# A change to a kernel

A Trainium2 kernel in raw Bass. Each change is traced through the code before it is run; then its result is given, and at the end why.

## The inputs

From the reference program:

~~~python
D_MODEL = 1024
BATCH = 1
SEQ = 256
DEPTH = 1
N_MIXERS = 4
HEAD_DIM = 64
N_Q_HEADS = D_MODEL // HEAD_DIM
N_KV_HEADS = 4
GQA_GROUP = N_Q_HEADS // N_KV_HEADS
ATTN_Q_DIM = N_Q_HEADS * HEAD_DIM
ATTN_KV_DIM = N_KV_HEADS * HEAD_DIM
ATTN_IN_DIM = ATTN_Q_DIM + 2 * ATTN_KV_DIM
SWA_WINDOW = 128
SWA_BLOCK = 128
MOBA_BLOCK = 256
MOBA_TOP_K = 3
MOBA_Q_CHUNK = 64
GLA_HEADS = 4
GLA_KEY_DIM = D_MODEL // (2 * GLA_HEADS)
GLA_VAL_DIM = D_MODEL // GLA_HEADS
GLA_GATE_RANK = 16
GLA_GATE_TEMP = 16.0
GLA_IN_DIM = 2 * GLA_HEADS * GLA_KEY_DIM + 2 * GLA_HEADS * GLA_VAL_DIM + GLA_GATE_RANK
HGRN_EXPAND = 128
HGRN_HEADS = D_MODEL // HGRN_EXPAND
HGRN_KEY_DIM = HGRN_EXPAND
HGRN_VAL_DIM = D_MODEL // HGRN_HEADS
HGRN_IN_DIM = 4 * D_MODEL
LIN_CHUNK = 64
D_FF = ((8 * D_MODEL + 3 * 256 - 1) // (3 * 256)) * 256
RMS_EPS = 1e-6
DEPTH_2 = 2
N_EVEN = (DEPTH_2 + 1) // 2
N_ODD = DEPTH_2 // 2
A_WIDTH = D_MODEL // 2
A_HEADS = 4
A_HEAD_DIM = A_WIDTH // A_HEADS
C_NOPE = 64
def setup_inputs(seed=0):
    out = dict(first_inputs(seed))
    for name, value in second_inputs(seed + 1).items():
        if name != "x":
            out[name + "_2"] = value
    return out
def setup_inputs(seed=0):
    import zlib
    import numpy as np
    out = dict(_drawn_inputs(seed))
    spreads = {}
    factors = {'norm_mix': 3.932,
     'norm_ffn': 3.049,
     'ab_norm_2': 3.131,
     'ab_head_g_2': 8.0,
     'ab_v_g_2': 6.694,
     'ab_bs_2': 6.406,
     'c_norm_2': 8.0,
     'c_q_g_2': 8.0,
     'c_kv_g_2': 8.0,
     'ffn_norm_2': 2.67,
     'final_norm_2': 2.84}
    for name, (base, spread) in spreads.items():
        noise = np.random.default_rng([zlib.crc32(name.encode()), seed]).standard_normal(out[name].shape)
        drawn = base * np.exp(spread * noise) if base else spread * noise
        out[name] = __import__('jax').numpy.asarray(drawn.astype(out[name].dtype))
    for name, factor in factors.items():
        out[name] = (out[name] * factor).astype(out[name].dtype)
    return out
~~~

## The kernel

This version passes the check below. Parts that the changes do not touch are left out, as marked.

~~~python
import math
from contextlib import ExitStack
import concourse.bass as bass
from concourse import mybir
F32 = mybir.dt.float32
F32R = mybir.dt.float32r
I32 = mybir.dt.int32
ALU = mybir.AluOpType
ACT = mybir.ActivationFunctionType
AX = mybir.AxisListType.X
P = 128
SEQ = 256
NT = SEQ // P
DM = 1024
KT = DM // P
# ... lines 16 to 24 left out
AH, AD = 4, 128
AW = AH * AD
BG = 4
CONV = 5
CH, CN, CR, CV = 16, 64, 32, 64
# ... lines 30 to 32 left out
QUADS = CH // 4
PAIRS = CH // 2
SCALE = CD ** -0.5
HALF = CR // 2
ROPE_BASE = 10000.0
SLOTS = 4
SLOT = 2048
class Chunk:
    def __init__(self, index, slot, use, prev, shape):
        self.index, self.slot, self.use, self.prev, self.shape = index, slot, use, prev, shape
def weight_schedule():
    uses = {s: [] for s in range(SLOTS)}
    count = [0]
    cycle = list(range(SLOTS))
    at = [0]
    sched = {}
    def add(phase, shape, slot=None):
# ... lines 50 to 73 left out
    at[0] = 0
# ... lines 75 to 99 left out
def build(nc, t_in, out):
    sched, n_chunks, plain_slot = weight_schedule()
    order = [c for phase in sched.values() for c in phase]
    ctx = ExitStack()
    with ctx:
        def sb(name, shape, dt=F32):
            return ctx.enter_context(nc.sbuf_tensor(name, shape, dt))
        w_raw = [sb(f"w_raw{s}", [P, SLOT]) for s in range(SLOTS)]
        w_hi = [sb(f"w_hi{s}", [P, SLOT], F32R) for s in range(SLOTS)]
        w_lo = [sb(f"w_lo{s}", [P, SLOT], F32R) for s in range(SLOTS)]
        def view(ring, ch):
            k, n = ch.shape
            return ring[ch.slot][:, 0:k * n].rearrange("p (k n) -> p k n", k=k)
        x_res = sb("x_res", [P, NT, DM])
        x_norm = sb("x_norm", [P, NT, DM])
        xT = sb("xT", [P, KT, 2, NT, P], F32R)
        xT_hi = xT[:, :, 0].rearrange("p k t c -> p t k c")
        xT_lo = xT[:, :, 1].rearrange("p k t c -> p t k c")
        gain = sb("gain", [P, 2, DM])
# ... lines 119 to 125 stand in the diff
        gain_cols = sb("gain_cols", [P, KT])
        ARENA = 13700
        arena = sb("arena", [P, ARENA])
# ... lines 129 to 147 left out
        used = [0]
        def take(parts, *shape):
            n = math.prod(shape)
            a = arena[0:parts, used[0]:used[0] + n]
            used[0] += n
            assert used[0] <= ARENA, used[0]
            if len(shape) == 1:
                return a
            names = "abcd"[:len(shape)]
            return a.rearrange(f"p ({' '.join(names)}) -> p {' '.join(names)}",
                               **{names[i]: shape[i] for i in range(len(shape))})
# ... lines 159 to 162 left out
        used[0] = 0
# ... lines 164 to 179 left out
        used[0] = 0
        PADW = SEQ + CONV - 1
        ab_pad = take(P, 8, PADW)
        ab_cv = take(P, 8, SEQ)
        ab_v1 = take(P, NT, AH, AD + 1)
        ab_u = take(P, BG, SEQ)
# ... lines 186 to 189 left out
        ab_num = take(P, 2, AH, NT, AD + 1)
        ab_sq = take(P, NT * BG, P)
        ab_ss = take(P, 8)
# ... lines 193 to 210 left out
        used[0] = 5168
        both_gains = take(P, DM)
        used[0] = num_at
        ab_junk = take(P, NT, DM)
        used[0] = num_at
# ... lines 216 to 223 left out
        used[0] = 0
# ... lines 225 to 227 left out
        c_qr = take(P, QUADS, SEQ)
        c_kr = take(P, SEQ)
        c_cs = take(P, 2, SEQ)
# ... lines 231 to 241 left out
        c_r = take(P, NT)
        c_nm = take(P, PAIRS, 2, NT)
# ... lines 244 to 251 stand in the diff
        c_of = x_norm[:, 0, 512:1024]
        c_rdx = x_norm[:, 1, 0:512].rearrange("p (t h e) -> p t h e", t=NT, h=4)
        psum = ctx.enter_context(nc.psum_tensor("bank", [P, 8, 512], F32))
        bank = [psum[:, i] for i in range(8)]
        S = {n: ctx.enter_context(nc.semaphore(n)) for n in (
            "hi_done lo_done mm_done acc_done head_loaded head3_loaded head4_loaded xq0_loaded xq1_loaded xq2_loaded xq3_loaded head_hi head_lo x0_loaded x1_loaded sinks_loaded small_loaded ws_loaded pos_loaded "
            "gain_loaded cgain_loaded consts_ready dist_step "
            "resid_ready ssq_ready rstd_ready xn_ready t_psum xTh_ready xTl_ready "
# ... lines 260 to 275 stand in the diff
        ).split()}
        loaded = [ctx.enter_context(nc.semaphore(f"slot{s}_loaded")) for s in range(SLOTS)]
        block = ctx.enter_context(nc.Block())
# ... lines 279 to 285 stand in the diff
        LAT_COLS = (slice(0, QL), slice(QL, QL + KVL))
        LAT_TILES = (slice(0, 3), slice(3, 5))
        LAT_BANK = (1, 0, 3, 2)
        V_BANK = ((4, 6), (5, 4))
# ... lines 290 to 296 stand in the diff
        DEFERRED = (4, 6)
        UNSCALED = (2, 3, 4, 5, 6)
        rstd_turn = {nt: i + 1 for i, nt in enumerate(nt for nt in norm_order if nt[0] not in UNSCALED)}
# ... lines 300 to 441 left out
        def _(pool):
            chain = [0]
            def step(ins):
                chain[0] += 1
                ins.then_inc(S["pool_chain"], 1)
                pool.wait_ge(S["pool_chain"], chain[0])
            def load_gain(n):
                src = norm_gain[n].rearrange("(a d) -> a d", a=1).broadcast_to([P, DM])
# ... lines 450 to 466 left out
            pool.tensor_copy(swa_rb, rstd[:].unsqueeze(2).broadcast_to([P, NT, P])).then_inc(S["swa_rb_ready"], 1)
# ... lines 468 to 514 left out
            pool.dma_start(decay.rearrange("p h c -> p (h c)"),
                           rows.rearrange("(a h) c -> a (h c)", a=1).broadcast_to([P, AH * 2 * SEQ])).then_inc(S["rows_loaded"], 16)
# ... lines 517 to 523 left out
            def group_rstd(sumsq, ready, count=1, at=slice(0, 8)):
                pool.wait_ge(S[sumsq], count)
                step(pool.tensor_scalar(ab_ms[:, at], ab_ss[:, at], 1.0 / P, EPS, ALU.mult, ALU.add))
                pool.tensor_tensor(ab_rs[:, at], ab_ms[:, at], minus_half[:, at], ALU.pow).then_inc(S[ready], 1)
            masks(0)
# ... lines 529 to 534 stand in the diff
                group_rstd("h_sumsq", "h_rstd", p + 1, slice(4 * p, 4 * p + 4))
            next_gain(4)
            pool.dma_start(c_gain[:, 0:QL], t_in["c_q_g_2"].broadcast_to([P, QL])).then_inc(S["cgain_loaded"], 16)
            pool.dma_start(c_gain[:, QL:QL + KVL], t_in["c_kv_g_2"].broadcast_to([P, KVL])).then_inc(S["cgain_loaded"], 16)
# ... lines 539 to 555 left out
        def _(act):
            chain = [0]
            def step(ins):
                chain[0] += 1
                ins.then_inc(S["act_chain"], 1)
                act.wait_ge(S["act_chain"], chain[0])
# ... lines 562 to 576 left out
            def high_upto(index):
                while split[0] < min(index, n_chunks):
                    high(order[split[0]])
                    split[0] += 1
            def sum_squares(n, t, js=(0, 1)):
                for j in js:
                    if n == 0:
                        act.wait_ge(S[("x0_loaded", "x1_loaded")[t]], 16)
                    elif n == 3:
                        act.wait_ge(S["xn_ready"], xn_turn(2, t, j))
                        act.activation(squares[:, t, HALF_D[j]], x_res[:, t, HALF_D[j]], ACT.Square, scale=DM ** -0.5,
                                       accum_out=ab_ssq[:, t, j:j + 1]).then_inc(S["ssq_ready"], 1)
# ... lines 589 to 594 left out
                    act.activation(aside, x_res[:, t, HALF_D[j]], ACT.Square, scale=DM ** -0.5,
                                   accum_out=ssq[:, t, j:j + 1]).then_inc(S["ssq_ready"], 1)
# ... lines 597 to 640 left out
            def swa_probabilities(g, half):
                if half == 0:
                    act.wait_ge(S["swa_nmax"], g + 1)
                for j in (2 * half, 2 * half + 1):
                    h = 4 * g + j
                    for t, (a, b) in enumerate(SWA_PARTS):
                        p = swa_s[:, g % 3, j, a:b]
                        act.activation(p, p, ACT.Exp, bias=swa_nm[:, t, h:h + 1],
                                       accum_out=swa_sum[:, t, h:h + 1]).then_inc(S["swa_probs"], 1)
# ... lines 650 to 773 left out
            act.wait_ge(S["mm_done"], c[4].index + 1)
            act.activation(g_raw, bank[0][0:16, 0:SEQ], ACT.Identity, bias=gate_b[:]).then_inc(S["g_raw_ready"], 1)
            act.wait_ge(S["pads_ready"], 1)
            high_upto(c[8].index + 1)
            def pairs(i):
                return bank[AB_BANK[i]][:].rearrange("p (a b) -> p a b", a=2)
# ... lines 780 to 786 stand in the diff
                last.then_inc(S["conv_begun"], 1)
                if i == 0:
# ... lines 789 to 792 left out
            def gating_u(i):
                ch = c[9 + i]
                act.wait_ge(S["mm_done"], ch.index + 1)
                act.activation(ab_u[:, 2 * i:2 * i + 2, :], pairs(9 + i), ACT.Gelu_apprx_tanh).then_inc(S["u_ready"], 1)
            def output_gate(i):
                ch = c[11 + i]
                act.wait_ge(S["mm_done"], ch.index + 1)
                act.activation(ab_sig[:, 2 * i:2 * i + 2, :], pairs(11 + i), ACT.Sigmoid).then_inc(S["sig_ready"], 1)
# ... lines 801 to 806 left out
            def numerators(h):
                for d in range(2):
                    act.wait_ge(S["num_psum"], 2 * h + d + 1)
                    act.activation(ab_num[:, d, h], bank[4 + d][:, 0:2 * (AD + 1)].rearrange("p (t v) -> p t v", t=NT),
                                   ACT.Copy).then_inc(S["num_ready"], 1)
            def full_high(j):
                act.wait_ge(S["ab_full"], j + 1)
# ... lines 814 to 819 stand in the diff
            decay_weights(1)
            act.wait_ge(S["conv_ready"], 4)
# ... lines 822 to 845 stand in the diff
            def relu_square(f, ch, i, buf, it=0):
                act.wait_ge(S["mm_done"], ch.index + 1 + 4 * it)
# ... lines 848 to 851 left out
                act.activation(ff_hi[buf][:], ff_act[:], ACT.Square).then_inc(S["ff2_hi"], 1)
            def relu_square_of_sum(f, i, buf, it=0):
# ... lines 854 to 857 left out
                act.activation(ff_hi[buf][:], ff_act[:], ACT.Square).then_inc(S["ff2_hi"], 1)
# ... lines 859 to 905 left out
            def latent_high(i):
                act.wait_ge(S["c_t_psum"], i + 1)
                t, k, src = latent_psum(i)
                act.activation(xT_hi[:, t, k, :], src, ACT.Copy).then_inc(S["c_xh"], 1)
            def high_values(ch):
                act.wait_ge(loaded[ch.slot], 16 * (ch.use + 1))
                act.wait_ge(S["mm_done"], ch.prev + 1)
                act.activation(headed(value_part(w_hi, ch), CV), raw_values(ch), ACT.Copy).then_inc(S["c_vh"], 1)
            def high_keys(ch):
                act.activation(headed(nope_part(w_hi, ch), CN), raw_nope(ch), ACT.Copy).then_inc(S["hi_done"], 1)
                split[0] += 1
            def high_queries(ch):
                act.wait_ge(loaded[ch.slot], 16 * (ch.use + 1))
                act.wait_ge(S["mm_done"], ch.prev + 1)
                act.activation(headed(nope_part(w_hi, ch), CN), raw_nope(ch), ACT.Copy)
                act.activation(headed(rope_part(w_hi, ch), CR), raw_rope(ch), ACT.Copy).then_inc(S["hi_done"], 1)
                split[0] += 1
            def values(count, i, t):
                act.wait_ge(S["c_v_psum"], count)
                act.activation(c_v[:, t, i * 512:(i + 1) * 512], bank[V_BANK[i][t]][:], ACT.Copy).then_inc(S["c_v_ready"], 1)
            def query_tiles(n):
# ... lines 927 to 935 stand in the diff
            high_values(kv[0])
            latent_high(0)
# ... lines 938 to 945 left out
            act.activation(c_cs.rearrange("p a b -> p (a b)"), bank[1][:], ACT.Copy, scale=-SCALE).then_inc(S["c_cs_ready"], 1)
# ... lines 947 to 952 left out
            values(4, 1, 1)
            high_queries(q[2])
# ... lines 955 to 961 stand in the diff
            query_tiles(2)
            def probabilities(p):
                act.wait_ge(S["c_nmax"], p + 1)
                if p >= 2:
                    act.wait_ge(S["c_pt_psum"], p - 1)
                for e in range(2):
                    h = 2 * p + e
                    for t in range(NT):
                        at = slice(t * SEQ, (t + 1) * SEQ)
                        act.activation(c_p[:, p % 2, e, at], bank[score_bank(p, e)][:, at], ACT.Exp, scale=-1.0,
                                       bias=c_nm[:, p, e, t:t + 1], accum_out=c_sum[:, t, h:h + 1]).then_inc(S["c_probs"], 1)
            def denominators(n):
# ... lines 974 to 976 left out
                act.activation(c_R, bank[1][:], ACT.Copy).then_inc(S["c_R_ready"], 1)
            def output_high(n):
# ... lines 979 to 987 stand in the diff
                probabilities(2 * n)
                probabilities(2 * n + 1)
# ... lines 990 to 1004 left out
        def _(dve):
            chain = [0]
            def step(ins):
                chain[0] += 1
                ins.then_inc(S["dve_chain"], 1)
                dve.wait_ge(S["dve_chain"], chain[0])
# ... lines 1011 to 1023 left out
            def low_upto(index):
                while split[0] < min(index, n_chunks):
                    low(order[split[0]])
                    split[0] += 1
# ... lines 1028 to 1130 left out
            def head_low(ch, at, ready, count, done):
                dve.wait_ge(ready, count)
# ... lines 1133 to 1135 left out
            for q in range(4):
# ... lines 1137 to 1139 left out
                else:
                    head_low(c[0], slice(6, 8), S["hi_done"], 1, S["lo_done"])
            for i in (1, 2):
# ... lines 1143 to 1152 stand in the diff
            dve.wait_ge(S["mm_done"], c[1].index + 1)
            k_ps = bank[4][:].rearrange("p (f t) -> p f t", f=2)
# ... lines 1155 to 1161 left out
            def queries(i):
                dve.wait_ge(S["mm_done"], c[2 + i].index + 1)
                dve.scalar_tensor_tensor(out=swa_qT[:, 2 * i:2 * i + 2, :],
                                         in0=bank[(6, 7, 4, 5)[i]][:].rearrange("p (a b) -> p a b", a=2), scalar=HD ** -0.5,
                                         in1=swa_R.unsqueeze(1).broadcast_to([P, 2, SEQ]),
                                         op0=ALU.mult, op1=ALU.mult).then_inc(S["swa_q_ready"], 1)
# ... lines 1168 to 1180 left out
            def swa_maxima(g):
                hs = slice(4 * g, 4 * g + 4)
# ... lines 1183 to 1330 left out
            scaled(1, 1)
            transposed_low(2, 1)
# ... lines 1333 to 1339 stand in the diff
                    for f in (2 * i, 2 * i + 1):
                        ins = dve.scalar_tensor_tensor(out=ab_cv[:, f], in0=ab_pad[:, f, j:j + SEQ],
                                                       scalar=pcols[:, 8 * j + f:8 * j + f + 1], in1=ab_cv[:, f],
# ... lines 1343 to 1345 left out
                    else:
                        ins.then_inc(S["conv_ready"], 1)
# ... lines 1348 to 1371 left out
            dve.tensor_copy(ab_t.rearrange("p t k h -> p (t k h)"), bank[1][:, 0:32]).then_inc(S["g_cols_ready"], 1)
# ... lines 1373 to 1378 left out
            dve.tensor_reduce(ab_ss[:], ab_sq[:], axis=AX, op=ALU.add).then_inc(S["vb_sumsq"], 1)
            def weighted_scores(h):
                dve.wait_ge(S["st_psum"], h + 1)
                dve.wait_ge(S["e_ready"], 4 * (h + 1))
                b = bank[2 + h % 2]
                for d, src, at, n in ((0, 0, 0, SEQ), (0, SEQ + P, 2 * P, P), (1, 0, 0, P), (1, SEQ, P, SEQ)):
                    e = ab_e[:, h % 2, d, at:at + n]
                    last = dve.scalar_tensor_tensor(out=e, in0=b[:, src:src + n], scalar=AD ** -0.5, in1=e,
                                                    op0=ALU.mult, op1=ALU.mult)
                last.then_inc(S["w_ready"], 1)
            def full_low(j):
                dve.wait_ge(S["ab_hi"], j + 1)
                k = ab_slot[j]
# ... lines 1392 to 1418 stand in the diff
                for d in range(2):
                    den = ab_num[:, d, hs, :, AD]
                    last = dve.scalar_tensor_tensor(out=ab_dd[:, d, hs], in0=den, scalar=-1.0, in1=den,
                                                    op0=ALU.mult, op1=ALU.max)
                step(last)
                for d in range(2):
                    last = dve.tensor_tensor(ab_dd[:, d, hs], ab_dd[:, d, hs], ab_em[:, d, :, hs].rearrange("p t h -> p h t"),
                                             ALU.max)
                step(last)
                step(dve.reciprocal(ab_rd[:, :, hs], ab_dd[:, :, hs]))
                for d in range(2):
                    n = ab_num[:, d, hs, :, 0:AD]
# ... lines 1431 to 1440 stand in the diff
                rs = ab_rs[:, 4 * p:4 * p + 4].rearrange("p (h t) -> p h t", t=NT).unsqueeze(3).broadcast_to([P, 2, NT, AD])
                dve.tensor_tensor(sq[:, hs], ab_num[:, 0, hs, :, 0:AD], rs, ALU.mult).then_inc(S["hn_ready"], 1)
            def gated_outputs(p):
                dve.wait_ge(S["sig_ready"], p + 1)
                dve.wait_ge(S["hT_psum"], p + 1)
                for h in (2 * p, 2 * p + 1):
                    dve.scalar_tensor_tensor(out=ab_cv[:, 4 + h], in0=bank[2 + p][:, (h % 2) * SEQ:(h % 2) * SEQ + SEQ],
# ... lines 1448 to 1467 stand in the diff
            low_upto(o[0].index + 1 + SLOTS)
            dve.wait_ge(S["ab_r2_ready"], NT)
# ... lines 1470 to 1476 left out
            def up_sum(f, ch, i, it=0):
                dve.wait_ge(S["mm_done"], ch.index + 1 + 4 * it)
                dve.tensor_reduce(ff_g[:], main_and_cross(2 * (i % 2)), axis=AX, op=ALU.add).then_inc(S["ff2_sum"], 1)
# ... lines 1480 to 1533 left out
            def latent_low(i):
                dve.wait_ge(S["c_xh"], i + 1)
                t, k, src = latent_psum(i)
# ... lines 1537 to 1567 left out
            def key_tiles(i, m):
                if m == 0:
                    dve.wait_ge(S["c_k_psum"], i + 1)
                else:
                    dve.wait_ge(S["mm_done"], sched["c_ukv"][i].index + 1)
# ... lines 1573 to 1590 stand in the diff
            rope_key(0)
            low_values(0)
# ... lines 1593 to 1606 left out
            key_tiles(1, 0)
            key_tiles(1, 1)
# ... lines 1609 to 1616 stand in the diff
                dve.tensor_reduce(c_nm[:, p].rearrange("p e t -> p (e t)"), psum[:, b:b + 2].rearrange("p b (t k) -> p (b t) k", t=NT),
                                  axis=AX, op=ALU.min).then_inc(S["c_nmax"], 1)
            def reciprocals(n):
                dve.wait_ge(S["c_probs"], 8 * (n + 1))
                hs = slice(4 * n, 4 * n + 4)
                dve.reciprocal(c_rden[:, :, hs], c_sum[:, :, hs]).then_inc(S["c_rden_ready"], 1)
# ... lines 1623 to 1629 stand in the diff
            def output(n):
                dve.wait_ge(S["c_o_psum"], 2 * n + 2)
# ... lines 1632 to 1635 left out
            def output_low(n):
                dve.wait_ge(S["c_oh"], n + 1)
                k = slice(2 * n, 2 * n + 2)
                dve.tensor_tensor(xT_lo[:, :, k, :], features(c_of), xT_hi[:, :, k, :].bitcast(F32),
# ... lines 1640 to 1649 stand in the diff
                maxima(2 * n + 1)
                transposed_p(2 * n - 1)
# ... lines 1652 to 1672 left out
        def _(pe):
            def product(out, sh, sl, mh, ml, first, last):
                pe.matmul(out, sh, mh, start=first, stop=False)
                pe.matmul(out, sh, ml, start=False, stop=False)
                return pe.matmul(out, sl, mh, start=False, stop=last)
            def arrived(ch, it=0, stride=0):
                pe.wait_ge(S["lo_done"], ch.index + 1 + it * stride)
            def feature_major(ch, dst, between=None):
                hi, lo = view(w_hi, ch), view(w_lo, ch)
                n = ch.shape[1]
                for f in range(max(1, n // P)):
                    w = min(n, P)
                    o = dst[0:w, f * SEQ:(f + 1) * SEQ].rearrange("p (t c) -> p t c", t=NT)
                    if f == 1 and between:
                        between()
                    for k in range(KT):
                        if ch.index in (1, 2) and f == 0 and k == KT // 2:
                            arrived(ch)
                        last = product(o, hi[:, k, f * w:(f + 1) * w], lo[:, k, f * w:(f + 1) * w],
                                       xT_hi[:, :, k, :], xT_lo[:, :, k, :], k == 0, k == KT - 1)
                last.then_inc(S["mm_done"], 1)
            def feature_stacked(ch, b):
                hi, lo = view(w_hi, ch), view(w_lo, ch)
# ... lines 1696 to 1703 left out
            def token_major(ch, dst, kts=KT, k0=0, ts=(0, 1), tile0=None, low_count=None, at=()):
                hi, lo = view(w_hi, ch), view(w_lo, ch)
# ... lines 1706 to 1718 left out
            def accumulate(ch, stat_hi, stat_lo, first=False, end=False, ts=(0, 1), js=(0, 1), phase_end=False, norm=None,
                           done=(1, 1)):
                hi, lo = view(w_hi, ch), view(w_lo, ch)
# ... lines 1722 to 1733 left out
            def operand_out(ch, i, **more):
                arrived(ch)
                accumulate(ch, lambda t, k: xT_hi[:, t, 2 * i + k, :], lambda t, k: xT_lo[:, t, 2 * i + k, :], **more)
# ... lines 1737 to 1949 left out
            def projection(i):
                arrived(c[i])
                feature_major(c[i], bank[AB_BANK[i]])
            def plain_visit(i, t, low_count=None, at=()):
# ... lines 1954 to 1957 left out
                hi, lo = view(w_hi, c[i]), view(w_lo, c[i])
# ... lines 1959 to 1993 left out
            def scores_T(h):
                if h == 0:
                    pe.wait_ge(S["qk_ready"], 1)
                    pe.wait_ge(S["v1_ready"], 2)
                if h >= 2:
                    pe.wait_ge(S["w_ready"], h - 1)
                b = bank[2 + h % 2]
                q, k = ab_pad[:, h, 0:SEQ], ab_pad[:, AH + h, 0:SEQ]
                pe.matmul(b[:, 0:SEQ], k[:, 0:P], q, start=True, stop=True)
                pe.matmul(b[:, SEQ:2 * SEQ], k[:, P:SEQ], q, start=True, stop=True).then_inc(S["st_psum"], 1)
            def summed(h):
                pe.wait_ge(S["w_ready"], h + 1)
                for d in range(2):
                    if h == 0:
                        pe.wait_ge(S["v1_ready"], 2)
                    else:
                        pe.wait_ge(S["num_ready"], 2 * (h - 1) + d + 1)
                    b = bank[4 + d]
                    w = ab_e[:, h % 2, d]
                    blocks = ((0, ((0, 0),)), (1, ((0, P), (1, 2 * P)))) if d == 0 else ((0, ((0, 0), (1, P))), (1, ((1, 2 * P),)))
                    for t, srcs in blocks:
                        for m, (s, at) in enumerate(srcs):
                            last = pe.matmul(b[:, t * (AD + 1):(t + 1) * (AD + 1)], w[:, at:at + P], ab_v1[:, s, h, :],
                                             start=m == 0, stop=m == len(srcs) - 1)
                    last.then_inc(S["num_psum"], 1)
            def spatial_mixing():
                pe.wait_ge(S["ws_loaded"], 32)
                pe.wait_ge(S["vn_ready"], 1)
                pe.wait_ge(S["u_ready"], 2)
                for g in range(BG):
                    for n in range(NT):
                        at = (g % 2) * SEQ + n * P
# ... lines 2026 to 2045 stand in the diff
                    for t in range(NT):
# ... lines 2047 to 2065 stand in the diff
                operand_out(o[2], AB_OUT_ORDER[2], ts=(t,))
                if t == 0:
                    pe.wait_ge(S["ab_lo"], 8)
# ... lines 2069 to 2103 left out
            def entry(part):
                def visit(t, low_count=None, at=()):
                    for i in range(2):
# ... lines 2107 to 2111 left out
                        hi, lo = view(w_hi, ch), view(w_lo, ch)
# ... lines 2113 to 2137 left out
            def values(i, t):
# ... lines 2139 to 2141 left out
                hi, lo = value_part(w_hi, ch), value_part(w_lo, ch)
# ... lines 2143 to 2152 left out
            def keys(i):
                ch = sched["c_ukv"][i]
                arrived(ch)
                hi, lo = nope_part(w_hi, ch), nope_part(w_lo, ch)
                for m in range(2):
                    for j in range(2):
                        last = feature_tile(bank[K_BANK[i][m]][:, j * SEQ:(j + 1) * SEQ], hi, lo, LAT_TILES[1], 2 * m + j)
                    last.then_inc(S["c_k_psum" if m == 0 else "mm_done"], 1)
            def query_tile(n, j):
                ch = sched["c_uq"][n]
                if j == 0:
                    arrived(ch)
                last = feature_tile(bank[QN_BANK[n]][:, j * SEQ:(j + 1) * SEQ], nope_part(w_hi, ch), nope_part(w_lo, ch),
                                    LAT_TILES[0], j)
                if j:
                    last.then_inc(S["c_qn_psum"], 1)
            def query_ropes(n):
                ch = sched["c_uq"][n]
                last = feature_tile(bank[QR_BANK[n // 2]][:, (n % 2) * SEQ:(n % 2 + 1) * SEQ], rope_part(w_hi, ch),
                                    rope_part(w_lo, ch), LAT_TILES[0], 0)
                last.then_inc(S["mm_done"], 1)
            def queries(n):
# ... lines 2175 to 2185 stand in the diff
            values(1, 0)
            pe.wait_ge(S["c_csT_ready"], 1)
# ... lines 2188 to 2197 left out
            pe.wait_ge(S["c_v_ready"], 1)
            values(1, 1)
            pe.wait_ge(S["c_v_ready"], 2)
            keys(1)
            pe.wait_ge(S["c_xl"], 4)
            pe.wait_ge(S["c_v_ready"], 3)
            queries(0)
            queries(1)
            pe.wait_ge(S["c_v_ready"], 4)
            for t in range(NT):
# ... lines 2208 to 2219 stand in the diff
                    pe.wait_ge(S["c_krT_ready"], 1)
# ... lines 2221 to 2228 stand in the diff
                        pe.matmul(bank[4 + i][:, t * SEQ:(t + 1) * SEQ], c_qr[at, n, t * P:(t + 1) * P], c_kr[at, :],
                                  start=t == 0, stop=False)
            def scores(p):
                if p == 4:
                    pe.wait_ge(S["c_qn_ready"], 4)
# ... lines 2234 to 2239 left out
            def transposed_p(p):
# ... lines 2241 to 2243 left out
                else:
                    pe.wait_ge(S["c_qn_ready"], 3)
# ... lines 2246 to 2251 left out
                last.then_inc(S["c_pt_psum"], 1)
            def denominators(n):
# ... lines 2254 to 2259 stand in the diff
                                            c_rdx[:, t, 2 * j:2 * j + 2, :].rearrange("p h e -> p (h e)"), ident[:])
                last.then_inc(S["c_R_psum"], 1)
# ... lines 2262 to 2268 stand in the diff
                for k in range(2):
                    for e in range(2):
                        h = 2 * p + e
                        last = pe.matmul(bank[0][64 * e:64 * e + 64, j * SEQ:(j + 1) * SEQ], c_v[:, k, h * CV:(h + 1) * CV],
# ... lines 2273 to 2286 stand in the diff
                scores(2 * n + 1)
                transposed_p(2 * n - 1)
# ... lines 2289 to 2337 left out
~~~

## The check

Each version is built for the chip and then run in the instruction-level simulator with its race detector on. The run must end, and the outputs must be finite and agree with the reference within bounds. A version can fail by a data race, a semaphore race, a deadlock, NaN or inf, wrong values, a read of memory that it has not written, or a refusal by the build. The simulator fills memory that was never written with NaN and refuses most reads of bytes that still belong to an earlier tile. The race detector takes semaphore waits and drains, with what follows from them, as order. Queue order serves between TensorE's matmuls and transposes, except in the row-tile case below; on another engine it does not order a compute instruction's write after an earlier compute instruction's read, whatever the distance. It also counts as data races, when nothing orders them, two engines on one PSUM bank and 32-partition quadrant, reads included; two matmuls from different row tiles of one tiling mode into one bank and quadrant; and two Pool instructions in which different Q7 cores both read or both write the same 16 partitions, the cores being counted from each operand's start partition. A wait on an engine's compute instruction covers its earlier compute instructions. Most reads of SBUF or PSUM bytes last written under another tensor's name are refused, padding included.

## Change 1, to the kernel above

~~~diff
--- before.py
+++ after.py
@@ -119,7 +119,6 @@
         ff_hi = [sb(f"ff_hi{i}", [P, 2, SEQ], F32R) for i in range(2)]
         ff_lo = [sb(f"ff_lo{i}", [P, 2, SEQ], F32R) for i in range(2)]
         ident = sb("ident", [P, P])
-        swap = sb("swap", [P, P])
         wsT = sb("wsT", [P, BG, P])
         bs_all = sb("bs_all", [P, BG, P])
         dist = sb("dist", [P, SWA_COLS])
@@ -244,8 +243,7 @@
         c_sum = take(P, NT, CH)
         c_rden = take(P, NT, CH)
         used[0] = pT_at
-        c_raw = (take(P, 2 * SEQ), x_norm[:, 1, 512:1024])
-        used[0] += 2 * SEQ
+        used[0] += 4 * SEQ
         c_tmp = take(P, 2 * SEQ)
         c_csT = take(P, 2 * NT * P).rearrange("p (w t j a i) -> p w t j a i", w=2, t=NT, j=4, a=2)
         c_R = x_norm[:, 0, 0:512]
@@ -260,16 +258,16 @@
             "rope_angle rope_ready "
             "act_chain dve_chain pool_chain ab_uh ab_ul ab_r2_ready ab_rc_ready ab_diag_ready ab_R_psum ab_scaled "
             "warm_ready gain_cols_loaded "
-            "head1_loaded head2_loaded swa_rb_ready swa_R_psum swap_ready "
+            "head1_loaded head2_loaded swa_rb_ready swa_R_psum "
             "ff1_gs ff1_us ff2_sum ff1_sg ff1_h ff1_t ff1_hi ff1_lo ff2_t ff2_relu ff2_h ff2_hi ff2_lo "
             "swa_q_ready swa_k_ready swa_v_ready swa_scores swa_biased swa_nmax swa_probs swa_pt_psum "
             "swa_pt_ready swa_sinks_ready swa_normed swa_o_psum swa_oh_ready swa_ol_ready "
             "g_raw_ready g4_loaded g_abs_ready g_ln_ready g_rows_ready g_cols_psum g_cols_ready g_em_ready "
-            "qk_padded conv_begun conv_ready qk_ready v1_ready u_ready vb_ready sig_ready "
+            "conv_begun conv_ready qk_ready v1_ready u_ready vb_ready sig_ready "
             "vb_sumsq vb_rstd vn_ready sp_psum sp_read rows_stored rows_loaded e_exp e_ready st_psum w_ready num_psum num_ready "
-            "h_sumsq h_rstd hn_ready hT_psum ab_full ab_hi ab_lo pads_ready "
+            "h_sum h_sumsq xT_free h_rstd hn_ready hT_psum ab_full ab_hi ab_lo pads_ready "
             "c_in0_done c_ssq c_var_ready c_rstd c_cn_ready c_kr4_ready c_csT_ready c_t_psum c_xh c_xl c_cs_psum c_cs_ready "
-            "c_vh c_vl c_v_psum c_v_ready c_k_psum c_k_ready c_qn_psum c_qn_ready c_raw_ready c_swap_psum c_rope_ready "
+            "c_vh c_vl c_v_psum c_v_ready c_k_psum c_k_ready c_qn_psum c_qn_ready c_rope_ready "
             "c_krT_psum c_krT_ready c_scores c_nmax c_probs c_pt_psum c_pt_ready c_rden_ready c_rdx_ready c_R_psum c_R_ready "
             "c_o_psum c_of_ready c_oh c_ol "
             "out_stored"
@@ -279,7 +277,7 @@
         ffn_phases = ("ffn2a", "ffn2b")
         AB_OUT_ORDER = (2, 3, 0, 1)
         ab_slot = (4, 5, 6, 7, 0, 1, 2, 3)
-        AB_BANK = (4, 5, 6, 7, 0, 1, 2, 3, 4, 6, 7, 6, 7)
+        AB_BANK = (4, 5, 6, 7, 0, 1, 2, 3, 4, 6, 7, 0, 1)
         phase_of_norm = {1: "swa_out", 2: "ffn1", 4: "ab_out", 5: "ffn2a", 6: "c_out", 7: "ffn2b"}
         additions = {n: i for i, n in enumerate(phase_of_norm)}
         LATENTS = ((0, 1), (0, 0), (1, 1), (1, 0))
@@ -290,7 +288,7 @@
         K_BANK = ((3, 1), (5, 0))
         QN_BANK = (6, 7, 3, 0)
         QR_BANK = (2, 1)
-        SWAP_BANK = (5, 0)
+        TURN = [(i + HALF) % CR for i in range(CR)]
         norm_order = [(n, t) for n in range(8) for t in range(NT)]
         xn_order = [(n, t) for n in (0, 1, 3, 2, 4, 5, 6, 7) for t in range(NT)]
         turn = {nt: i + 1 for i, nt in enumerate(norm_order)}
@@ -529,6 +527,12 @@
             masks(1)
             group_rstd("vb_sumsq", "vb_rstd")
             masks(2)
+            pool.wait_ge(S["sp_read"], BG)
+            pool.wait_ge(S["u_ready"], 2)
+            pool.wait_ge(S["qk_ready"], 1)
+            for g in range(BG):
+                pool.tensor_tensor(ab_cv[:, g].rearrange("p (n t) -> p n t", n=NT), ab_sq[:, 2 * g:2 * g + 2, :],
+                                   ab_u[:, g].rearrange("p (n t) -> p n t", n=NT), ALU.mult).then_inc(S["ab_full"], 1)
             masks(3)
             pool.wait_ge(S["vn_ready"], 1)
             for p in range(2):
@@ -780,7 +784,7 @@
             for i in range(4):
                 ch = c[5 + i]
                 act.wait_ge(S["mm_done"], ch.index + 1)
-                act.activation(ab_pad[:, 2 * i:2 * i + 2, 2:2 + SEQ], pairs(5 + i), ACT.Copy).then_inc(S["qk_padded"], 1)
+                act.activation(ab_pad[:, 2 * i:2 * i + 2, 2:2 + SEQ], pairs(5 + i), ACT.Copy)
                 for f in range(2):
                     j = 8 * (CONV // 2) + 2 * i + f
                     last = act.activation(ab_cv[:, 2 * i + f], pairs(5 + i)[:, f], ACT.Copy, scale=pcols[:, j:j + 1])
@@ -814,6 +818,14 @@
                 k = ab_slot[j]
                 act.activation(xT_hi[:, :, k, :], ab_cv[:, j, :].rearrange("p (t c) -> p t c", t=NT),
                                ACT.Copy).then_inc(S["ab_hi"], 1)
+            def output_squares(p):
+                act.wait_ge(S["h_sum"], p + 1)
+                for h in (2 * p, 2 * p + 1):
+                    for t in range(NT):
+                        at = 2 * h + t
+                        last = act.activation(ab_num[:, 1, h, t, 0:AD], ab_num[:, 0, h, t, 0:AD], ACT.Square,
+                                              accum_out=ab_ss[:, at:at + 1])
+                last.then_inc(S["h_sumsq"], 1)
             act.wait_ge(S["g_cols_ready"], 1)
             act.activation(ab_em.rearrange("p d t h -> p t d h"), ab_t[:, :, 2:4, :], ACT.Exp, scale=-1.0).then_inc(S["g_em_ready"], 1)
             decay_weights(0)
@@ -822,24 +834,24 @@
             act.activation(ab_pad[:, :, 0:SEQ], ab_cv[:], ACT.Silu).then_inc(S["qk_ready"], 1)
             gating_u(0)
             gating_u(1)
+            high_upto(c[10].index + 1 + SLOTS)
             numerators(0)
             decay_weights(2)
-            high_upto(c[9].index + 1 + SLOTS)
             numerators(1)
             decay_weights(3)
-            high_upto(c[10].index + 1 + SLOTS)
             numerators(2)
+            for j in range(4):
+                act.wait_ge(S["xT_free"], j // 2 + 1)
+                full_high(j)
+            output_squares(0)
+            numerators(3)
+            high_upto(c[11].index + 1 + SLOTS)
             output_gate(0)
             output_gate(1)
-            for j in range(4):
+            output_squares(1)
+            high_upto(c[12].index + 1 + SLOTS)
+            for j in range(4, 8):
                 full_high(j)
-            numerators(3)
-            high_upto(c[11].index + 1 + SLOTS)
-            full_high(4)
-            full_high(5)
-            high_upto(c[12].index + 1 + SLOTS)
-            full_high(6)
-            full_high(7)
             o = sched["ab_out"]
             high_upto(o[0].index + 1 + SLOTS)
             high_upto(o[1].index + 1 + SLOTS)
@@ -927,9 +939,6 @@
                 act.wait_ge(S["c_qn_psum"], n + 1)
                 act.activation(c_qn[:, 2 * n:2 * n + 2, :].rearrange("p a b -> p (a b)"), bank[QN_BANK[n]][:],
                                ACT.Copy, scale=-SCALE).then_inc(S["c_qn_ready"], 1)
-            def rope_raw(j):
-                act.wait_ge(S["mm_done"], sched["c_uq"][2 * j + 1].index + 1)
-                act.activation(c_raw[j], bank[QR_BANK[j]][:], ACT.Copy).then_inc(S["c_raw_ready"], 1)
             kv, q, o = sched["c_ukv"], sched["c_uq"], sched["c_out"]
             latent_squares(0)
             latent_squares(1)
@@ -955,7 +964,6 @@
             query_tiles(0)
             high_queries(q[3])
             query_tiles(1)
-            rope_raw(0)
             act.wait_ge(S["c_krT_psum"], 1)
             act.activation(c_kr, bank[4][:, 0:SEQ], ACT.Copy).then_inc(S["c_krT_ready"], 1)
             high_upto(o[0].index + 1)
@@ -979,9 +987,8 @@
                 act.wait_ge(S["c_of_ready"], n + 1)
                 act.activation(xT_hi[:, :, 2 * n:2 * n + 2, :], features(c_of), ACT.Copy).then_inc(S["c_oh"], 1)
             probabilities(0)
+            probabilities(1)
             query_tiles(3)
-            rope_raw(1)
-            probabilities(1)
             high_half(o[1], 0)
             high_half(o[1], 1)
             for n in range(1, QUADS):
@@ -1143,10 +1150,6 @@
                 head_low(c[i], slice(0, 4), S["head_hi"], 3 + i, S["head_lo"])
                 head_low(c[i], slice(4, 8), S["hi_done"], 1 + i, S["lo_done"])
             split[0] = 3
-            dve.wait_ge(S["consts_ready"], 1)
-            for a in range(2):
-                dve.tensor_copy(swap.rearrange("p (j a i) -> p j a i", a=2, i=HALF)[:, :, a],
-                                ident.rearrange("p (j a i) -> p j a i", a=2, i=HALF)[:, :, 1 - a]).then_inc(S["swap_ready"], 1)
             low_upto(SLOTS)
             dve.wait_ge(S["swa_R_psum"], 1)
             step(dve.tensor_copy(swa_R, bank[2][:, 0:SEQ]))
@@ -1333,7 +1336,6 @@
             dve.wait_ge(S["small_loaded"], 32)
             low_upto(c[8].index + 1)
             def conv(i):
-                dve.wait_ge(S["qk_padded"], i + 1)
                 dve.wait_ge(S["conv_begun"], i + 1)
                 taps = [j for j in range(CONV) if j != CONV // 2]
                 for j in taps:
@@ -1392,27 +1394,21 @@
                 dve.tensor_tensor(xT_lo[:, :, k, :], ab_cv[:, j, :].rearrange("p (t c) -> p t c", t=NT),
                                   xT_hi[:, :, k, :].bitcast(F32), ALU.subtract).then_inc(S["ab_lo"], 1)
             weighted_scores(0)
+            weighted_scores(1)
             dve.wait_ge(S["vb_rstd"], 1)
             dve.tensor_tensor(vb, vb, ab_rs.unsqueeze(2).broadcast_to([P, 8, P]), ALU.mult).then_inc(S["vn_ready"], 1)
-            weighted_scores(1)
             low_upto(c[12].index + 1)
             dve.wait_ge(S["sp_psum"], 1)
-            dve.wait_ge(S["u_ready"], 2)
             dve.wait_ge(S["ws_loaded"], 32)
-            dve.wait_ge(S["qk_ready"], 1)
             for g in range(BG):
                 sp_out = bank[6 + g // 2][:, (g % 2) * SEQ:(g % 2) * SEQ + SEQ].rearrange("p (n t) -> p n t", n=NT)
                 last = dve.scalar_tensor_tensor(out=ab_sq[:, 2 * g:2 * g + 2, :], in0=sp_out, scalar=pcols[:, 44 + g:45 + g],
                                                 in1=bs_all[:, g:g + 1, :].broadcast_to([P, NT, P]),
                                                 op0=ALU.mult, op1=ALU.add)
                 last.then_inc(S["sp_read"], 1)
-            dve.wait_ge(S["sp_read"], BG)
-            for g in range(BG):
-                dve.tensor_tensor(ab_cv[:, g].rearrange("p (n t) -> p n t", n=NT), ab_sq[:, 2 * g:2 * g + 2, :],
-                                  ab_u[:, g].rearrange("p (n t) -> p n t", n=NT), ALU.mult).then_inc(S["ab_full"], 1)
+            low_upto(c[9].index + 1 + SLOTS)
             weighted_scores(2)
-            low_upto(c[9].index + 1 + SLOTS)
-            def sumsq_of_outputs(p):
+            def sum_of_ways(p):
                 hs = slice(2 * p, 2 * p + 2)
                 dve.wait_ge(S["num_ready"], 4 * (p + 1))
                 dve.wait_ge(S["g_em_ready"], 1)
@@ -1431,10 +1427,7 @@
                     last = dve.tensor_tensor(n, n, ab_rd[:, d, hs].unsqueeze(3).broadcast_to([P, 2, NT, AD]), ALU.mult)
                 step(last)
                 hsum = ab_num[:, 0, hs, :, 0:AD]
-                step(dve.tensor_tensor(hsum, hsum, ab_num[:, 1, hs, :, 0:AD], ALU.add))
-                step(dve.tensor_tensor(sq[:, hs], hsum, hsum, ALU.mult))
-                dve.tensor_reduce(ab_ss[:, 4 * p:4 * p + 4], ab_sq[:, 4 * p:4 * p + 4], axis=AX,
-                                  op=ALU.add).then_inc(S["h_sumsq"], 1)
+                dve.tensor_tensor(hsum, hsum, ab_num[:, 1, hs, :, 0:AD], ALU.add).then_inc(S["h_sum"], 1)
             def normalised_outputs(p):
                 hs = slice(2 * p, 2 * p + 2)
                 dve.wait_ge(S["h_rstd"], p + 1)
@@ -1448,20 +1441,20 @@
                                              scalar=pcols[:, 40 + h:41 + h], in1=ab_sig[:, h],
                                              op0=ALU.mult, op1=ALU.mult).then_inc(S["ab_full"], 1)
             sq = ab_sq.rearrange("p (h t) c -> p h t c", t=NT)
-            sumsq_of_outputs(0)
+            sum_of_ways(0)
             weighted_scores(3)
+            for j in range(4):
+                full_low(j)
             low_upto(c[10].index + 1 + SLOTS)
             normalised_outputs(0)
-            for j in range(4):
-                full_low(j)
+            sum_of_ways(1)
+            low_upto(c[11].index + 1 + SLOTS)
             gated_outputs(0)
-            sumsq_of_outputs(1)
             full_low(4)
             full_low(5)
             normalised_outputs(1)
-            low_upto(c[11].index + 1 + SLOTS)
+            low_upto(c[12].index + 1 + SLOTS)
             gated_outputs(1)
-            low_upto(c[12].index + 1 + SLOTS)
             full_low(6)
             full_low(7)
             o = sched["ab_out"]
@@ -1573,18 +1566,20 @@
                 at = 4 * i + 2 * m
                 dve.tensor_copy(c_kn[:, at:at + 2, :].rearrange("p a b -> p (a b)"),
                                 bank[K_BANK[i][m]][:]).then_inc(S["c_k_ready"], 1)
-            def turned(w):
-                return c_cs[:, w:w + 1, :].broadcast_to([P, 2, SEQ])
-            def rope_cos(j):
-                dve.wait_ge(S["c_raw_ready"], j + 1)
-                dve.tensor_tensor(c_qr[:, 2 * j:2 * j + 2, :], bank[QR_BANK[j]][:].rearrange("p (a b) -> p a b", a=2),
-                                  turned(0), ALU.mult)
-            def rope_sin(j):
-                dve.wait_ge(S["c_swap_psum"], j + 1)
-                tmp = c_tmp.rearrange("p (a b) -> p a b", a=2)
-                step(dve.tensor_tensor(tmp, bank[SWAP_BANK[j]][:].rearrange("p (a b) -> p a b", a=2), turned(1), ALU.mult))
-                q = c_qr[:, 2 * j:2 * j + 2, :]
-                dve.tensor_tensor(q, q, tmp, ALU.add).then_inc(S["c_rope_ready"], 1)
+            def turned(w, count):
+                return c_cs[:, w:w + 1, :].broadcast_to([P, count, SEQ])
+            def rope_queries(n, count):
+                dve.wait_ge(S["mm_done"], sched["c_uq"][n + count - 1].index + 1)
+                src = bank[QR_BANK[n // 2]][:, (n % 2) * SEQ:(n % 2 + count) * SEQ]
+                q = c_qr[:, n:n + count, :]
+                tmp = c_tmp[:, 0:count * SEQ]
+                turn = tmp.rearrange("p (a b) -> p a b", a=count)
+                dve.tensor_tensor(q, src.rearrange("p (a b) -> p a b", a=count), turned(0, count), ALU.mult)
+                if n:
+                    dve.wait_ge(S["c_rope_ready"], n)
+                step(dve.stream_shuffle(tmp, src, TURN))
+                step(dve.tensor_tensor(turn, turn, turned(1, count), ALU.mult))
+                dve.tensor_tensor(q, q, turn, ALU.add).then_inc(S["c_rope_ready"], count)
             q, o = sched["c_uq"], sched["c_out"]
             latent_norm(0)
             latent_norm(1)
@@ -1609,8 +1604,9 @@
             low_queries(q[2])
             dve.wait_ge(S["c_cs_ready"], 1)
             low_queries(q[3])
-            rope_cos(0)
-            rope_sin(0)
+            rope_queries(0, 2)
+            low_upto(o[0].index + 1)
+            rope_queries(2, 1)
             def maxima(p):
                 dve.wait_ge(S["c_scores"], p + 1)
                 b = score_bank(p, 0)
@@ -1623,7 +1619,7 @@
             def transposed_p(p):
                 dve.wait_ge(S["c_pt_psum"], p + 1)
                 if p == 1:
-                    dve.wait_ge(S["c_rope_ready"], 2)
+                    dve.wait_ge(S["c_rope_ready"], QUADS)
                 if p >= 2:
                     dve.wait_ge(S["c_o_psum"], p - 1)
                 dve.tensor_copy(c_pT[:, p % 2].rearrange("p e k c -> p e (k c)"), psum[:, 2:4]).then_inc(S["c_pt_ready"], 1)
@@ -1640,10 +1636,8 @@
                                   ALU.subtract).then_inc(S["c_ol"], 1)
             maxima(0)
             maxima(1)
-            low_upto(o[0].index + 1)
-            rope_cos(1)
+            rope_queries(3, 1)
             transposed_p(0)
-            rope_sin(1)
             for n in range(1, QUADS):
                 reciprocals(n - 1)
                 maxima(2 * n)
@@ -2026,20 +2020,36 @@
                         last = pe.matmul(bank[6 + g // 2][:, at:at + P], ab_vb[:, n, g * P:(g + 1) * P], wsT[:, g, :],
                                          start=True, stop=True)
                 last.then_inc(S["sp_psum"], 1)
-            pe.wait_ge(S["qk_padded"], 4)
             pe.wait_ge(S["vb_ready"], 2)
             projection(9)
             projection(10)
+            pe.wait_ge(S["conv_begun"], 4)
             scores_T(0)
             scores_T(1)
-            summed(0)
-            spatial_mixing()
+            def after_first_sums():
+                summed(0)
+                spatial_mixing()
+            arrived(c[11])
+            feature_major(c[11], bank[AB_BANK[11]], between=after_first_sums)
             scores_T(2)
             summed(1)
-            pe.wait_ge(S["sp_read"], BG)
-            projection(11)
-            scores_T(3)
-            summed(2)
+            pe.wait_ge(S["g_cols_ready"], 1)
+            def last_projection():
+                arrived(c[12])
+                hi, lo = view(w_hi, c[12]), view(w_lo, c[12])
+                for f in range(2):
+                    at = slice(f * P, (f + 1) * P)
+                    o = bank[AB_BANK[12]][:, f * SEQ:(f + 1) * SEQ].rearrange("p (t c) -> p t c", t=NT)
+                    if f:
+                        scores_T(3)
+                        summed(2)
+                    for n, k in enumerate(ab_slot):
+                        last = product(o, hi[:, k, at], lo[:, k, at], xT_hi[:, :, k, :], xT_lo[:, :, k, :], n == 0, n == KT - 1)
+                        if f and n in (1, 3):
+                            last.then_inc(S["xT_free"], 1)
+                last.then_inc(S["mm_done"], 1)
+            last_projection()
+            summed(3)
             def outputs_T(p):
                 pe.wait_ge(S["hn_ready"], p + 1)
                 for h in (2 * p, 2 * p + 1):
@@ -2047,19 +2057,17 @@
                         at = (h % 2) * SEQ + t * P
                         last = pe.transpose(bank[2 + p][:, at:at + P], ab_sq[:, 2 * h + t, :], ident[:])
                 last.then_inc(S["hT_psum"], 1)
-            projection(12)
-            outputs_T(0)
-            summed(3)
             o = sched["ab_out"]
             pe.wait_ge(S["ab_lo"], 2)
-            pe.wait_ge(S["sig_ready"], 2)
+            pe.wait_ge(S["sp_read"], BG)
             operand_out(o[0], AB_OUT_ORDER[0], first=True, ts=(1,), done=None)
             pe.wait_ge(S["num_ready"], 8)
             operand_out(o[0], AB_OUT_ORDER[0], first=True, ts=(0,), done=(0, 1))
+            outputs_T(0)
             pe.wait_ge(S["ab_lo"], 4)
-            operand_out(o[1], AB_OUT_ORDER[1], ts=(0,))
+            for t in range(NT):
+                operand_out(o[1], AB_OUT_ORDER[1], ts=(t,))
             outputs_T(1)
-            operand_out(o[1], AB_OUT_ORDER[1], ts=(1,))
             for t in range(NT):
                 if t == 0:
                     pe.wait_ge(S["ab_lo"], 6)
@@ -2175,11 +2183,6 @@
                 for j in range(2):
                     query_tile(n, j)
                 query_ropes(n)
-            def swapped(j):
-                pe.wait_ge(S["c_raw_ready"], j + 1)
-                if j:
-                    pe.wait_ge(S["c_qn_ready"], 4)
-                pe.matmul(bank[SWAP_BANK[j]][:], swap[:], c_raw[j], start=True, stop=True).then_inc(S["c_swap_psum"], 1)
             pe.wait_ge(S["c_xl"], 2)
             values(0, 0)
             latent_transposes(2)
@@ -2208,12 +2211,7 @@
                 last = pe.transpose(bank[4][:, t * P:(t + 1) * P], c_kr4[:, t].rearrange("p j e -> p (j e)"), ident[:])
             last.then_inc(S["c_krT_psum"], 1)
             pe.wait_ge(S["c_k_ready"], 2)
-            for j in range(2):
-                query_tile(2, j)
-            pe.wait_ge(S["c_k_ready"], 3)
-            pe.wait_ge(S["swap_ready"], 2)
-            swapped(0)
-            query_ropes(2)
+            queries(2)
             pe.wait_ge(S["c_k_ready"], 4)
             def ropes(n):
                 if n == 0:
@@ -2221,8 +2219,7 @@
                     pe.wait_ge(S["c_qn_ready"], 2)
                 else:
                     pe.wait_ge(S["c_probs"], 8 * n)
-                if n % 2 == 0:
-                    pe.wait_ge(S["c_rope_ready"], n // 2 + 1)
+                pe.wait_ge(S["c_rope_ready"], max(2, n + 1))
                 for t in range(NT):
                     for i in range(4):
                         at = slice(CR * i, CR * i + CR)
@@ -2254,6 +2251,8 @@
                 pe.wait_ge(S["c_rdx_ready"], n + 1)
                 if n:
                     pe.wait_ge(S["c_R_ready"], n)
+                else:
+                    pe.wait_ge(S["c_rope_ready"], QUADS)
                 for j in range(2):
                     for t in range(NT):
                         last = pe.transpose(bank[1][:, (2 * j + t) * P:(2 * j + t + 1) * P],
@@ -2262,7 +2261,7 @@
             def outputs(p):
                 pe.wait_ge(S["c_pt_ready"], p + 1)
                 if p == 0:
-                    pe.wait_ge(S["c_rope_ready"], 2)
+                    pe.wait_ge(S["c_qn_ready"], QUADS)
                 if p >= 2 and p % 2 == 0:
                     pe.wait_ge(S["c_of_ready"], p // 2)
                 j = p % 2
@@ -2273,14 +2272,11 @@
                                          c_pT[:, p % 2, e, k, :], start=k == 0, stop=k == 1)
                 last.then_inc(S["c_o_psum"], 1)
             o = sched["c_out"]
-            query_tile(QUADS - 1, 0)
             ropes(0)
             scores(0)
             scores(1)
-            query_tile(QUADS - 1, 1)
-            query_ropes(QUADS - 1)
+            queries(QUADS - 1)
             transposed_p(0)
-            swapped(1)
             for n in range(1, QUADS):
                 ropes(n)
                 scores(2 * n)
~~~

### Trace

1. Hunks in order.
- `swap`, `c_raw`, `SWAP_BANK`, `rope_raw`, `swapped` and their semaphores go; the arena offset stays (`4 * SEQ`); `TURN` is new.
- `qk_padded` goes; `h_sum` and `xT_free` come.
- `AB_BANK[11]`, `[12]` move from banks 6, 7 to 0, 1.
- Pool takes over the gating product into `ab_cv[:, 0:4]` (`ab_full` 1 to 4).
- ACT: new `output_squares` (writes `ab_num[:, 1]`, `ab_ss`); `full_high(0..3)` now precedes `output_gate`; `query_tiles(3)` follows `probabilities(1)`.
- DVE: `sum_of_ways` ends on `h_sum`; `rope_queries` uses `stream_shuffle` out of `bank[QR_BANK]`; `c_rope_ready` counts 2, 3, 4.
- PE: projection 11 is interleaved with `summed(0)`, `last_projection` with `summed(2)`; `outputs_T(0)` moves later; new waits in `ropes`, `denominators`, `outputs`.

2. `qk_padded` removed. The pad copy precedes `last.then_inc(S["conv_begun"], 1)` on ACT, so DVE's wait `conv_begun >= i + 1` covers it. PE's `projection(9)` (bank 6) now runs behind `vb_ready >= 2` only. ACT's conv loop reads banks 1, 2, 3, 4, not 6 or 7. `scores_T(0)` (bank 2) and `summed(0)` (bank 4) follow `conv_begun >= 4`. Closed.

3. Projection 11 into bank 0. The printed readers are `g_raw` (ACT, before `conv_begun`, covered by step 2's wait) and later `output_gate(0)`. Other gate uses of bank 0 are in omitted lines. Can the open group lose its written-bits? Each half `f` runs `k == 0` to `KT - 1` in full, and `between` runs between the halves on banks 4 to 7. The second `start` clears bits, not data, per the Trainium skill's "PSUM — Partial Sum Buffer". Bank 1: ACT's read is covered by `conv_begun`, DVE's `ab_t` read by `pe.wait_ge(S["g_cols_ready"], 1)`.

4. `ab_full` from two engines. Pool gives 1 to 4, DVE's `gated_outputs` gives 5 to 8. Could DVE increment first? `gated_outputs(0)` follows `full_low(3)`, which waits `ab_hi >= 4`, which follows `ab_full >= 4` on ACT. Only Pool can supply those four. Pool's operands are all SBUF, starting at partition 0, so every Q7 core keeps its own 16 partitions. Its write to `ab_cv` follows the Silu read by `qk_ready`.

5. `ab_sq`: Pool reads it, and `normalised_outputs(0)` overwrites `sq[:, 0:2]`. `full_low(0..3)` now precedes it and carries `ab_full >= 4`. `normalised_outputs(1)` comes later still. The spatial writes into `ab_sq` versus the earlier `vb_sumsq` reduce: DVE waits `vb_rstd`, which Pool raises after `vb_sumsq`. Ordered.

6. `xT_free`. In `last_projection`, `f = 1` walks k = 4, 5, 6, 7, 0, 1, 2, 3. Increments come after n = 1 (k = 5) and n = 3 (k = 7). `full_high(0), (1)` write k = 4, 5 after `xT_free >= 1`, and `(2), (3)` write k = 6, 7 after 2. Later products read only k = 0 to 3. `full_high(4..7)` write k = 0 to 3 after `output_gate(1)`, which waits `mm_done >= c[12].index + 1`. `xT_lo` follows through `ab_hi`.

7. Deadlock in this phase? PE order: `summed(2)` needs `w_ready >= 3`; DVE gives it after `low_upto(c[9].index + 1 + SLOTS)`, which needs ACT's `high_upto(c[10]...)`, placed before `numerators(0)` and needing only projections 9 and 10. `scores_T(3)` needs `w_ready >= 2`. ACT `numerators(2)` gets `num_psum` 5, 6 from `summed(2)`, then `xT_free` follows on PE with no further wait. `output_squares(0)` needs `h_sum 1`: `sum_of_ways(0)` needs `num_ready >= 4`, given earlier. `summed(3)` needs `w_ready 4` (`weighted_scores(3)`, `st_psum 4`, `e_ready 16` from Pool's `masks(3)`, behind `decay_weights(3)`) and `num_ready` 5, 6. `outputs_T(0)` needs `hn_ready 1`: DVE passes `low_upto(c[10]...)`, then `h_rstd 1` from Pool after `h_sumsq 1`. `output_squares(1)` needs `sum_of_ways(1)`, which needs `num_ready 8`, earlier on ACT. No cycle in printed lines.

8. `output_squares`. It overwrites `ab_num[:, 1, h]` after DVE's add read it: `h_sum` orders that. It writes `ab_ss` after Pool's read for `vb_rstd`: DVE waited `vb_rstd` before raising `h_sum`. Column `at = 2 * h + t` gives 0 to 3 for p = 0 and 4 to 7 for p = 1, matching `ab_rs` as `(h t)`. Pool's read of columns 0 to 3 is disjoint from the p = 1 writes. The fp32 `accum_out` has the form used in `sum_squares`.

9. Banks of `ab_out`. The wait changes from `sig_ready >= 2` to `sp_read >= BG`. `accumulate`'s banks are left out. The printed waits guard banks 6, 7 (spatial reads; `u_ready` was waited earlier) for tile 1 and banks 4, 5 (`num_ready >= 8`) for tile 0. The gates now read banks 0, 1. `outputs_T(0)` writes bank 2 after `w_ready 4`, which covers `weighted_scores(2)` and `(3)`.

10. `rope_queries` values. `TURN[i] = (i + 16) % 32` swaps the two halves of each 32-partition head, the same exchange as `swap`, which took half `1 - a` of the identity. The permutation is its own inverse, so direction is immaterial. The Trainium skill's "VectorE: DVE Perf Modes" lists a 32-way shuffle and gives `STREAM_SHUFFLE` a rate with a PSUM operand. One PSUM input per instruction holds: `c_cs` is SBUF. The builder's exact signature is not printed.

11. DVE neighbours. The cos product writes `q`; `step` after the shuffle covers it before the add reads `q`. The shuffle overwrites `c_tmp` after the previous add read it: `c_rope_ready >= n` is 2 for n = 2 and 3 for n = 3, exactly the previous add. For n = 0, earlier users of `c_tmp` are in omitted lines.

12. Rope banks. `rope_queries(0, 2)` reads bank 2 after `mm_done` of `c_uq[1]`. `QN_BANK[2] = 3`, so `queries(2)` leaves bank 2 alone. `rope_queries(2, 1)` reads bank 1, columns 0 to 255. PE's `query_ropes(3)` writes bank 1, columns 256 to 511: the same bank. What orders them? `ropes(0)` waits only `c_rope_ready >= 2`. But `query_ropes(3)` needs more: `scores(0)`, `scores(1)` precede it, and lines 2234 to 2239 of `scores` are omitted.

13. That gap needs testing. DVE runs `rope_queries(2, 1)` before `maxima(0)`, so any PE wait that follows from `c_nmax` or `c_probs` would close it. Between `ropes(0)` and `query_ropes(3)` the printed waits are `c_krT_ready`, `c_qn_ready >= 2`, `c_rope_ready >= 2` and `arrived(c_uq[3])`, with `lo_done` from `low_queries(q[3])`, earlier on DVE. `scores(0)` and `(1)` accumulate onto banks 4 to 7 opened by `ropes(0)`; their operands are `c_qn` and `c_kn`, not anything after `maxima(0)`, which itself waits `c_scores >= 1`. A wait on `c_nmax >= 1` in `scores(1)` would close it; the printed pattern waits `c_probs` in `ropes(n)` for bank reuse. ACT's `c_qn_ready` up to 3 precedes `probabilities(0)`, so it carries nothing from DVE's third rope. No printed line orders DVE's two reads of bank 1 against PE's write. The PSUM page counts different columns of one bank and quadrant as a collision.

14. Remaining waits. `denominators(0)` writes bank 1 after `c_rope_ready >= 4`; `outputs(0)` writes bank 0 after `c_qn_ready >= 4`; `transposed_p(0)` writes bank 2 after `ropes(0)`'s wait. These close.

15. Weighing. The first phase closes throughout. The open pair is `rope_queries(2, 1)` reading bank 1 against `query_ropes(3)` writing it. In time, DVE likely finishes first, since PE has many matmuls in between, and the bytes are disjoint; an omitted wait in `scores` may also close it. On the printed lines it is unordered, so the forecast is a data race on bank 1.

Verdict before the run: it fails with a data race (chance of passing: 42 in 100).

### Result

The version failed with a data race.

~~~text
PsumBankConflict: PSUM bank conflict (core 0): PE WRITE(bank) and the earlier DVE READ(bank) both use PSUM bank 1, partitions 0-31, and nothing orders them: the earlier instruction is DVE instruction #481 and engine PE is only synchronized with DVE instructions through #478.
Prior Instruction I-2182 : DVE StreamShuffle wait:S[c_rope_ready]>=2 out=[dt.float32@arena_set+11008:[[13700, 128], [1, 256]]] in=[dt.float32@bank_set+512:[[4096, 128], [1, 256]]] mask=(16, 17, 18, 19, 20, 21, 22, 23, 24, 25, 26, 27, 28, 29, 30, 31, 0, 1, 2, 3, 4, 5, 6, 7, 8, 9, 10, 11, 12, 13, 14, 15)  update:S[dve_chain]++1
Current Instruction I-5234 :  PE Matmult out=[dt.float32@bank_set+768:[[4096, 128], [1, 256]]] in=[dt.float32r@xT_set:[[4096, 128], [1, 256]], dt.float32r@w_hi1_set+768:[[2048, 128], [1, 128]]] start_tensor_calc=True stop_tensor_calc=False tile_size=(128, 128) tile_position=(0, 0) 
~~~

## Trying a fix

Steps 12, 13 and 15 found this fault: DVE #481, the `StreamShuffle` of `rope_queries(2, 1)`, reads bank 1 at 512, and `query_ropes(3)` writes it at 768. PE is ordered only through #478. It needs `c_rope_ready >= 3` immediately before that write.

~~~diff
--- before.py
+++ after.py
@@ -2176,4 +2176,6 @@
                     last.then_inc(S["c_qn_psum"], 1)
             def query_ropes(n):
+                if n == QUADS - 1:
+                    pe.wait_ge(S["c_rope_ready"], n)
                 ch = sched["c_uq"][n]
                 last = feature_tile(bank[QR_BANK[n // 2]][:, (n % 2) * SEQ:(n % 2 + 1) * SEQ], rope_part(w_hi, ch),
~~~

The third increment sits on the final add of `rope_queries(2, 1)`, so it covers both bank 1 reads. DVE needs only `c_uq[2]` and the split of `o[0]` before it, both likely independent of `query_ropes(3)`. The fourth increment follows that product's `mm_done`, hence this wait, so the count is safe. The remaining risk is a second fault hidden by the first, such as an earlier user of `c_tmp` in left-out lines. Chance of passing: 82 in 100.

The patched version passed the check.

The run confirms that this order cures the race and that no second fault hid behind it in the simulator; the patched version was not run on a chip. The wait gives up the overlap of `query_ropes(3)` with `rope_queries(2, 1)`. It also holds PE through the two arithmetic steps after the shuffle, which no longer read the bank. A wait directly before `queries(QUADS - 1)` would be another place.

## Why change 1 failed

The deciding rule is in the Trainium skill's "PSUM — Partial Sum Buffer": two engines on one bank and quadrant collide, disjoint columns included. In the kernel before the change, bank 1's rope readers, `rope_raw(1)` and `rope_cos(1)`, followed `mm_done` of `c_uq[3]`, so both halves were already written. On a chip an overlap raises `PSUM_COLLISION` and the reader mostly gets wrong data, per that page; whether the two overlap in time there is not run.

The trace in hindsight. Steps 12 and 13 decided it, and they hold. The result settles step 13's doubt: the left-out lines in `scores` give PE no sufficient order on DVE. It also shows that the build accepts `stream_shuffle` from PSUM with the `TURN` mask, left open in step 10. Steps 3, 7, 9, 11 and 14 rested partly on left-out lines; the patched version adds only the one wait and passes, so the simulator found nothing there.

To carry over. When a change starts reading one half of a PSUM bank before the matmuls that fill the other half, check that those later matmuls are ordered after that read, by a wait of their own or through a chain of waits; disjoint columns of one bank and quadrant do not separate two engines.
